# A change to a kernel

A Trainium2 kernel in raw Bass. Each change is traced through the code before it is run; then its result is given, and at the end why.

## The inputs

From the reference program:

~~~python
D_MODEL = 1024
BATCH = 1
SEQ = 128
DEPTH = 2
DEC_BATCH = 1
DEC_SEQ = 128
PAST_LEN = 128
GRID_W = 64
ROPE_BASE = 10000.0
HEAD_DIM = 64
A_HEADS = 6
A_KV_HEADS = 2
A_GROUP = A_HEADS // A_KV_HEADS
WINDOW = 128
WBLK = 128
B_HEADS = 4
NA_KH = 8
NA_KW = 16
C_HEADS = 6
C_Q_RANK = 256
C_KV_RANK = 128
C_NOPE = 64
C_ROPE = 32
C_V = 64
MIX_W = (A_HEADS + B_HEADS + C_HEADS) * HEAD_DIM
IN_WIDTHS = (A_HEADS * HEAD_DIM, A_KV_HEADS * HEAD_DIM, A_KV_HEADS * HEAD_DIM,
             B_HEADS * HEAD_DIM, B_HEADS * HEAD_DIM, B_HEADS * HEAD_DIM,
             C_Q_RANK, C_KV_RANK, C_ROPE)
IN_COLS = sum(IN_WIDTHS)
HEAD_SCALE = HEAD_DIM ** -0.5
C_SCALE = (C_NOPE + C_ROPE) ** -0.5
QBLK = 128
N_EXPERTS = 64
TOP_K = 6
MOE_GROUPS = 8
MOE_TOPK_GROUPS = 4
D_EXPERT = 256
D_SHARED = 256
ROUTED_SCALE = 2.5
MOE_BLK = 128
NEG = -1e30
EPS = 1e-6
kernel_name = "hybrid_dit_prefix_step"
~~~

The reference program's inputs, by name, type and shape:

~~~text
x_prompt: float32 [1, 128, 1024]
x_sample: float32 [1, 128, 1024]
cache_a_k: float32 [1, 2, 128, 2, 64]
cache_a_v: float32 [1, 2, 128, 2, 64]
cache_b_k: float32 [1, 2, 128, 4, 64]
cache_b_v: float32 [1, 2, 128, 4, 64]
cache_c_kv: float32 [1, 2, 128, 128]
cache_c_krope: float32 [1, 2, 128, 32]
c: float32 [1, 1024]
c_ctx: float32 [1024]
norm1_g: float32 [2, 1024]
norm2_g: float32 [2, 1024]
w_ada: float32 [2, 1024, 6144]
b_ada: float32 [2, 6144]
w_in: float32 [2, 1024, 1824]
a_sink: float32 [2, 6]
b_rpb: float32 [2, 4, 15, 31]
c_q_norm_g: float32 [2, 256]
c_w_uq: float32 [2, 256, 576]
c_kv_norm_g: float32 [2, 128]
c_w_ukv: float32 [2, 128, 768]
w_out: float32 [2, 1024, 1024]
router_w: float32 [2, 1024, 64]
router_bias: float32 [2, 64]
exp_w_gate: float32 [2, 64, 1024, 256]
exp_w_up: float32 [2, 64, 1024, 256]
exp_w_down: float32 [2, 64, 256, 1024]
sh_w_gate: float32 [2, 1024, 256]
sh_w_up: float32 [2, 1024, 256]
sh_w_down: float32 [2, 256, 1024]
final_norm_g: float32 [1024]
~~~

## The kernel

This version passes the check below. Parts that the changes do not touch are left out, as marked.

~~~python
from contextlib import ExitStack
import numpy as np
import concourse.bass as bass
from concourse import mybir
F32 = mybir.dt.float32
BF16 = mybir.dt.bfloat16
I32 = mybir.dt.int32
ALU = mybir.AluOpType
ACT = mybir.ActivationFunctionType
AX = mybir.AxisListType
P = 128
DEPTH, D, T = 2, 1024, 128
KD = D // P
NG = 2
HD, NH = 64, 16
A_H, A_KV, B_H, C_H = 6, 2, 4, 6
A_GROUP = A_H // A_KV
CQ, CKV, CR, CN = 256, 128, 32, 64
CD = CN + CR
WIDTHS = (A_H * HD, A_KV * HD, A_KV * HD, B_H * HD, B_H * HD, B_H * HD, CQ, CKV, CR)
OFF = [sum(WIDTHS[:i]) for i in range(len(WIDTHS) + 1)]
O_QA, O_KA, O_VA, O_QB, O_KB, O_VB, O_CQ, O_CKV, O_KR, IN_COLS = OFF
NZ = IN_COLS // 4
HEAD_SCALE = HD ** -0.5
C_SCALE = CD ** -0.5
GRID_W, NA_KH, NA_KW = 64, 8, 16
# ... lines 27 to 29 left out
E, TOP_K, GROUPS, TOP_G, DE = 64, 6, 8, 4, 256
# ... lines 31 to 50 left out
def chunk_loads():
    loads = []
    for i, (kind, u) in enumerate(ORDER):
        if i == LOOP:
            loads += [(part, -1, e) for part in PARTS for e in range(2)]
        loads += [(part, i, e) for part in PARTS for e in range(FEW[kind])]
    return loads
LOADS = chunk_loads()
LIGHT = min(u for kind, u in ORDER if kind == "Q")
# ... lines 60 to 65 stand in the diff
V_B, V_N1, V_N2, V_QG, V_C, V_F, V_ROWS = 0, 48, 56, 64, 66, 82, 90
C_ROT64, C_ROT32, C_MASK, C_ID, C_UP = 0, 64, 96, 224, 352
# ... lines 68 to 70 left out
    row, col = (t // GRID_W).astype(np.float32), (t % GRID_W).astype(np.float32)
    k = np.zeros((P, C_COLS), np.float32)
    for at, dim in ((C_ROT64, HD), (C_ROT32, CR)):
# ... lines 74 to 93 left out
    for kind, u in ORDER:
# ... lines 95 to 99 left out
def backbone(nc, I, consts, skew, rows, O):
    y_prompt, y_sample, new_ak, new_av, new_bk, new_bv, new_ckv, new_kr = O
    ctx = ExitStack()
    with ctx:
        def sb(name, shape, dt=F32):
            return ctx.enter_context(nc.sbuf_tensor(name, shape, dt))
        def carve(buf):
            at = [0]
            def view(shape, parts=P):
                n = int(np.prod(shape))
                v = buf[0:parts, at[0]:at[0] + n]
                at[0] += n
                assert at[0] <= buf.shape[1]
                if len(shape) == 1:
                    return v
                names = "abcd"[:len(shape)]
                return v.rearrange(f"p ({' '.join(names)}) -> p {' '.join(names)}", **dict(zip(names, shape)))
            return view
# ... lines 118 to 122 left out
        ht = sb("ht", [P, KD, NG * T])
        wide = sb("wide", [P, NG, D])
        z = sb("z", [P, NG, IN_COLS])
        h2 = z[:].rearrange("p t c -> p (t c)")[:, 0:NG * D].rearrange("p (t d) -> p t d", t=NG)
# ... lines 127 to 134 left out
        modl = sb("modl", [P, DEPTH, 48, NG])
# ... lines 136 to 140 left out
        shr = sb("shr", [P, NG * E])
        w_uq = sb("w_uq", [P, 2, C_H * CD])
        w_ukv = sb("w_ukv", [P, C_H * 2 * HD])
        w_router = sb("w_router", [P, KD, E])
        rbias = sb("rbias", [P, E])
        kvg = sb("kvg", [P, CKV])
        sink = sb("sink", [P, NH])
        nsink = sb("nsink", [P, NH])
        cache = sb("cache", [P, 2 * A_KV * HD + 2 * B_H * HD + CKV + CR])
# ... lines 150 to 164 stand in the diff
        cqt = lat([2, NG, T])
        ckvt = lat([KEYT, T])
        qc = lat([NG, C_H, CD])
        pt = carve(pt_buf)([2, 512])
        nmax = sb("nmax", [P, NH])
# ... lines 170 to 176 stand in the diff
        lg = route_view([NG, E])
        mask = route_view([NG, E])
        top8 = route_view([NG, GROUPS, 8])
        gsc = route_view([NG, GROUPS])
        g8 = route_view([NG, GROUPS])
# ... lines 182 to 219 left out
        x1g = kt_buf[:, 0:KD * NG * T].rearrange("p (c n) -> p c n", c=KD)
        row16, row1 = rdiag[0:16, 0, :], rdiag[0:1, 1, :]
        by_expert = ada_sb[0:E, 0:4 * T]
        beyond = rdiag[:].rearrange("p g n -> p (g n)")[0:E, 0:2 * T]
        ps = ctx.enter_context(nc.psum_tensor("ps", [P, 8, 512], F32))
        ident = tbl[:, C_ID:C_ID + P]
        xview = ps[:, 0:4, :].rearrange("p b (c n) -> p (b c) n", c=2)
        cache_ak, cache_av = cache[:, 0:128], cache[:, 128:256]
        cache_bk, cache_bv = cache[:, 256:512], cache[:, 512:768]
        cache_ckv, cache_kr = cache[:, 768:896], cache[:, 896:928]
# ... lines 230 to 232 left out
        ada_first = [1, 1 + len(ada_late[0])]
        ada_at = [[(2, 4, 5), (7, 8, 9)], [(4, 6, 8)]]
# ... lines 235 to 254 left out
        s_sp = sem("s_sp")
        s_set = sem("s_set")
# ... lines 257 to 264 stand in the diff
                 "tt", "sa", "y0", "y1", "ya", "yb", "added", "x2",
                 "htn", "fin", "fin_t", "fin_c", "cval")
        S = {n: sem("s_" + n) for n in names}
# ... lines 268 to 283 left out
        def landed(l, n):
            c = chunk_of(l, n)
            upto = [LOADS[j] for m in range(l) for j in range(len(LOADS)) if chunk_of(m, j) == c]
            upto += [LOADS[j] for j in range(n + 1) if chunk_of(l, j) == c]
# ... lines 288 to 297 stand in the diff
                return cache_av[:, o:o + HD] if key_tile == 2 else z[:, key_tile, O_VA + o:O_VA + o + HD]
            if h < A_H + B_H:
# ... lines 300 to 344 stand in the diff
            sp.dma_start(wide[:, 0, :], I["x_prompt"][0]).then_inc(s_x, 16)
            sp.dma_start(wide[:, 1, :], I["x_sample"][0]).then_inc(s_x, 16)
            for l in range(DEPTH):
                for lo, src in ((V_B, I["b_ada"][l].rearrange("(r p) -> r p", p=P)),
# ... lines 349 to 354 left out
                    sp.dma_start(vec_rows[lo:lo + src.shape[0], l, :], src).then_inc(s_vec, 16)
            done = 0
            for l in range(DEPTH):
                w_in, w_out = I["w_in"][l], I["w_out"][l]
                es = entries[l]
                for i, ent in enumerate(es):
                    q = slots[l][ent]
                    dst = ring[:, q, :]
# ... lines 363 to 448 left out
        def _(pool):
            def small_loads(l):
                for dst, src in ((w_uq[:], I["c_w_uq"][l].rearrange("(k p) n -> p k n", p=P)),
                                 (w_ukv[:], I["c_w_ukv"][l]),
# ... lines 453 to 459 stand in the diff
                                 (cache_bv, I["cache_b_v"][0, l].rearrange("t h d -> t (h d)")),
                                 (cache_ckv, I["cache_c_kv"][0, l]),
                                 (cache_kr, I["cache_c_krope"][0, l])):
                    pool.dma_start(dst, src).then_inc(s_small, 16)
            def bias_table(l):
                for h in range(B_H):
                    for r in range(3):
# ... lines 467 to 469 left out
                        src = I["b_rpb"][l, h, rr:rr + 1, :].to_broadcast([GRID_W, RPB_C])
                        pool.dma_start(out, src).then_inc(s_skew1, 16)
# ... lines 472 to 474 left out
            pool.memset(sink[:], NEG).then_inc(s_set, 1)
# ... lines 476 to 481 left out
            for l in range(DEPTH):
                pool.wait_ge(S["ms"], 2 * l + 1)
                pool.tensor_tensor(rs[:], ms[:], mhalf[:, 0:NG], ALU.pow).then_inc(S["rs"], 1)
                if l == 0:
                    pool.wait_ge(s_skew0, 16)
# ... lines 487 to 493 stand in the diff
                        src = bass.AP(skew.tensor, skew.offset + rr * BB + NA_KW - 1,
                                      [[BW, GRID_W], [3 * BB, B_H], [1, GRID_W]])
                        pool.dma_start(bias_b[r * GRID_W:(r + 1) * GRID_W, :, c * GRID_W:(c + 1) * GRID_W],
                                       src).then_inc(s_bias, 16)
                pool.wait_ge(S["stat_d"], l + 1)
                pool.tensor_tensor(rst[:], st[:], mhalf[:, 0:4], ALU.pow).then_inc(S["stat_r"], 1)
                pool.wait_ge(S["z_d"], 4 * l + 2)
# ... lines 501 to 504 left out
                pool.dma_start(new_kr[0, l], z[:, 0, O_KR:IN_COLS]).then_inc(s_out, 16)
                pool.wait_ge(S["lat_d"], l + 1)
                pool.dma_start(new_ckv[0, l], z[:, 0, O_CKV:O_KR]).then_inc(s_out, 16)
# ... lines 508 to 514 stand in the diff
                pool.wait_ge(s_shift, 16 * (l + 1))
                pool.wait_ge(s_out, 96 * (l + 1))
                for t in range(NG):
                    pool.wait_ge(S["h2_a"], 2 * l + t + 1)
                    pool.tensor_tensor(h2[:, t, :].rearrange("p (b c a) -> p c a b", b=KD, c=KD),
                                       wide[:, t, :].rearrange("p (c a b) -> p c a b", b=KD, c=KD),
                                       shift_rows.rearrange("p (c g a b) -> p g c a b", g=NG, b=KD, c=KD)[:, t],
                                       ALU.add).then_inc(S["h2"], 1)
# ... lines 523 to 533 left out
        def _(pe):
# ... lines 535 to 584 left out
            for l in range(DEPTH):
# ... lines 586 to 622 left out
                for i in range(KEYT):
                    src = cache_ckv if i == 2 else z[:, i, O_CKV:O_KR]
                    last = pe.transpose(ps[:, 1, i * T:(i + 1) * T], src, ident)
                last.then_inc(S["kcq_t"], 1)
                pe.wait_ge(S["z_d"], 4 * l + 4)
# ... lines 628 to 630 left out
                pe.wait_ge(S["kcq_c"], 2 * l + 2)
                half = C_H * CD // 2
                for t in range(NG):
                    for n in range(2):
                        for c in range(2):
# ... lines 636 to 673 stand in the diff
                    tiles = (0,) if t == 0 else (1, 2)
# ... lines 675 to 689 stand in the diff
                def weighted_values(n):
                    t, h0, nh = score_groups[n]
# ... lines 692 to 711 stand in the diff
                scores(1)
                for n in range(NSG):
                    if n == 5:
                        pe.wait_ge(S["row_c"], l + 1)
# ... lines 716 to 743 stand in the diff
                    for i, at in enumerate(ada_at[l]):
# ... lines 745 to 756 stand in the diff
                def norm2_of(k):
# ... lines 758 to 761 left out
                    pe.wait_ge(S["x1g"], KD * l + k + 1)
# ... lines 763 to 765 left out
                    if k == KD - 1:
                        last.then_inc(S["logit"], 1)
                for c in range(KD):
# ... lines 769 to 774 stand in the diff
                    last.then_inc(S["y_mm"], 1)
# ... lines 776 to 778 left out
                for t in range(NG):
# ... lines 780 to 782 left out
                    last.then_inc(S["h2_t"], 1)
# ... lines 784 to 966 left out
        def _(act):
            own = [0]
            def then(ins):
                own[0] += 1
                ins.then_inc(s_act, 1)
                act.wait_ge(s_act, own[0])
# ... lines 973 to 981 left out
            for l in range(DEPTH):
                mod = modl[:, l]
                squares(S["x2"] if l else S["xt_c"], 4 * (l - 1))
                if l == 0:
                    act.wait_ge(S["cols_c"], 1)
                    act.activation(ctanh[:].rearrange("p a b -> p (a b)"), colsl[:, 0, V_C:V_C + 2 * KD], ACT.Tanh,
                                   scale=0.5).then_inc(S["ctanh"], 1)
                act.wait_ge(S["hn"], 2 * l + 1)
                act.wait_ge(S["mod"], 2 * l + 1)
                for c in range(4, KD):
                    for g in range(NG):
                        last = act.activation(ht[:, c, g * T:(g + 1) * T], ht[:, c, g * T:(g + 1) * T], ACT.Identity,
                                              scale=gs1[:, c, g:g + 1], bias=mod[:, c, g:g + 1])
# ... lines 995 to 1002 left out
                for t in range(NG):
                    act.wait_ge(S["z_mm"] if t == 0 else S["win_mm"], l + 1 if t == 0 else NWIN * (l + 1))
                    act.activation(z[:, t, NZ:2 * NZ], ps[:, 4 * t + 1, 0:NZ], ACT.Copy).then_inc(S["z_a"], 1)
                act.wait_ge(S["lat_d"], l + 1)
                for t in range(NG):
                    act.activation(z[:, t, 3 * NZ:O_CQ], ps[:, 4 * t + 3, 0:O_CQ - 3 * NZ], ACT.Copy)
                    act.activation(z[:, t, O_KR:IN_COLS], ps[:, 4 * t + 3, O_KR - 3 * NZ:NZ], ACT.Copy)\
                        .then_inc(S["z_a"], 1)
# ... lines 1011 to 1020 stand in the diff
                    act.wait_ge(S["nmax"], NSG * l + n + 1)
                    if n >= 2:
                        act.wait_ge(S["p_t"], NSG * l + n - 1)
# ... lines 1024 to 1029 stand in the diff
                    if n >= 2:
                        act.wait_ge(S["pv"], NSG * l + n - 1)
# ... lines 1032 to 1054 stand in the diff
                    act.activation(wide[:, c // 4, o:o + 256], xt[:, c, :], ACT.Square).then_inc(S["sq"], 1)
                act.wait_ge(S["lg"], l + 1)
                act.activation(score[:].rearrange("p a b -> p (a b)"), lg[:].rearrange("p a b -> p (a b)"), ACT.Tanh,
                               scale=0.5).then_inc(S["rtanh"], 1)
                for t in range(NG):
                    act.wait_ge(S["h2_t"], 2 * l + t + 1)
                    act.activation(wide[:, t, :].rearrange("p (h n) -> p h n", h=2), ps[:, 2 + 2 * t:4 + 2 * t, :], ACT.Copy,
                                   scale=rs[:, t:t + 1]).then_inc(S["h2_a"], 1)
# ... lines 1063 to 1107 left out
        def _(dve):
            own = [0]
            def then(ins):
                own[0] += 1
                ins.then_inc(s_dve, 1)
                dve.wait_ge(s_dve, own[0])
# ... lines 1114 to 1155 left out
            def ada_add(n):
                al, third = ([ada_early] + ada_late[0] + ada_late[1])[n]
                dve.wait_ge(S["ada_t"], n + 1)
                lo = 16 * third
                dve.tensor_tensor(modl[:, al, lo:lo + 16, :].rearrange("p (q j) g -> p j q g", q=4),
                                  ps[:, 6, :].rearrange("p (j q r) -> p j q r", j=4, q=4)[:, :, :, 0:NG],
                                  colsl[:, al, V_B + lo:V_B + lo + 16].rearrange("p (q j) -> p j q", q=4).unsqueeze(3)
                                  .to_broadcast([P, 4, 4, NG]), ALU.add).then_inc(S["ada_add"], 1)
# ... lines 1164 to 1170 left out
            dve.wait_ge(S["ada_add"], 1)
            gains(0, gs1, 8, V_N1)
            done = xdone = 0
            for l in range(DEPTH):
# ... lines 1175 to 1179 left out
                norm(2 * l + 1, 5, gs1, 0, mod)
                dve.wait_ge(S["stat_a"], l + 1)
                dve.tensor_scalar(st[:, 0:2], st[:, 0:2], 1.0 / CQ, EPS, ALU.mult, ALU.add)
                dve.tensor_scalar(st[:, 2:4], st[:, 2:4], 1.0 / CKV, EPS, ALU.mult, ALU.add).then_inc(S["stat_d"], 1)
# ... lines 1184 to 1190 stand in the diff
                for t in range(NG):
                    dve.tensor_scalar(z[:, t, O_CQ:O_CKV], ps[:, 4 * t + 3, O_CQ - 3 * NZ:O_CKV - 3 * NZ],
                                      rst[:, t:t + 1], None, ALU.mult)
                    last = dve.scalar_tensor_tensor(z[:, t, O_CKV:O_KR],
# ... lines 1195 to 1205 left out
                dve.wait_ge(S["z_d"], 4 * l + 4)
                dve.wait_ge(S["z_a"], 4 * l + 4)
                def rotate(x, at, width, heads, signal=None):
                    cos = tbl[:, at:at + width].unsqueeze(1).to_broadcast([P, heads, width])
                    sin = tbl[:, at + width:at + 2 * width].unsqueeze(1).to_broadcast([P, heads, width])
                    tmp = [rtmp[:, i, 0:heads * width].rearrange("p (h w) -> p h w", h=heads) for i in range(4)]
                    dve.tensor_tensor(tmp[0], x[:, :, 0, :], cos, ALU.mult)
                    dve.tensor_tensor(tmp[1], x[:, :, 1, :], sin, ALU.mult)
                    dve.tensor_tensor(tmp[2], x[:, :, 1, :], cos, ALU.mult)
                    then(dve.tensor_tensor(tmp[3], x[:, :, 0, :], sin, ALU.mult))
                    dve.tensor_tensor(x[:, :, 0, :], tmp[0], tmp[1], ALU.subtract)
                    last = dve.tensor_tensor(x[:, :, 1, :], tmp[2], tmp[3], ALU.add)
                    if signal is None:
                        then(last)
# ... lines 1220 to 1226 stand in the diff
                                             .rearrange("p (t n) -> p t n", t=NG),
                                             cols[:, V_QG + c:V_QG + c + 1], None, ALU.mult)
# ... lines 1229 to 1297 stand in the diff
                    for g in range(NG):
                        o = (c // 4) * 256 + g * T
# ... lines 1300 to 1302 left out
                    last.then_inc(S["x1"], 1)
                    dve.wait_ge(S["x1"], KD * l + c + 1)
# ... lines 1305 to 1307 left out
                    last.then_inc(S["x1g"], 1)
# ... lines 1309 to 1449 left out
                    dve.tensor_copy(xexp[:, E:E + XU], urow[0:1, XU:2 * XU]).then_inc(S["more"], 1)
# ... lines 1451 to 1526 left out
def kernel(**inputs):
# ... lines 1528 to 1537 left out
    skew = nc.dram_tensor("skew", (B_H, 3, BB), F32, kind="Internal").ap()
# ... lines 1539 to 1543 left out
~~~

## The check

Each version is built for the chip and then run in the instruction-level simulator with its race detector on. The run must end, and the outputs must be finite and agree with the reference within bounds. A version can fail by a data race, a semaphore race, a deadlock, NaN or inf, wrong values, a read of memory that it has not written, or a refusal by the build. The simulator fills memory that was never written with NaN and refuses most reads of bytes that still belong to an earlier tile.

## Change 1, to the kernel above

~~~diff
--- before.py
+++ after.py
@@ -60,6 +60,9 @@
 PLACE = list(range(LIGHT)) + list(range(LIGHT + 2, E)) + [LIGHT, LIGHT + 1]
 KEYT = 3
 KH = A_KV + B_H + C_H
+PAIRS = A_GROUP + B_H // 2
+QSLOTS, KSLOTS = PAIRS + C_H, 1 + B_H // 2 + C_H
+TURN = (0, 1, 2, 11, 3, 4, 5, 10, 6, 13, 8, 15, 7, 12, 9, 14)
 BW = GRID_W + 2 * (NA_KW - 1)
 BB = 6144
 RPB_R, RPB_C = 2 * NA_KH - 1, 2 * NA_KW - 1
@@ -150,15 +153,15 @@
         bias_b = sb("bias_b", [P, B_H, T])
         st = sb("st", [P, 4])
         rst = sb("rst", [P, 4])
-        kc_buf = sb("kc_buf", [P, KEYT * C_H * CD])
+        route_buf = sb("route_buf", [P, KEYT * C_H * CD])
         vc_buf = sb("vc_buf", [P, KEYT * C_H * HD])
         heads = sb("heads", [P, 2 * CHUNK])
-        qt_buf, pr_buf, pt_buf = heads[:, 0:2048], heads[:, 2048:3072], heads[:, 3072:4096]
+        qt_buf, pt_buf = heads[:, 0:QSLOTS * NG * T], heads[:, QSLOTS * NG * T:QSLOTS * NG * T + 1024]
         kt_buf = sb("kt_buf", [P, KEYT * KH * T])
-        kc = carve(kc_buf)([KEYT, C_H, CD])
         vc = carve(vc_buf)([KEYT, C_H, HD])
-        qt = carve(qt_buf)([NH, T])
-        kt = carve(kt_buf)([KEYT, KH, T])
+        qt = carve(qt_buf)([QSLOTS, NG, T])
+        kt = carve(kt_buf)([KEYT, KSLOTS, T])
+        pr_buf = kt_buf[:, KEYT * KSLOTS * T:]
         pr = carve(pr_buf)([2, 512])
         rtmp = carve(pr_buf)([4, 256])
         lat = carve(ht[:].rearrange("p a b -> p (a b)"))
@@ -170,7 +173,7 @@
         sums = sb("sums", [P, NH])
         esink = sb("esink", [P, NH])
         rden = sb("rden", [P, NH])
-        route_view, plan_view = carve(kc_buf), carve(vc_buf)
+        route_view, plan_view = carve(route_buf), carve(vc_buf)
         score = route_view([NG, E])
         selv = route_view([NG, E])
         repl = route_view([NG, E])
@@ -257,8 +260,8 @@
         s_dve, s_act, s_pool = sem("s_dve"), sem("s_act"), sem("s_pool")
         names = ("xt_t", "xt_c", "vec_t", "cols_c", "ctanh", "csilu", "ada_mm", "ada_c", "ada_t", "ada_add", "win_mm", "mod", "sq", "ssq", "ms", "zl_mm", "rs", "rdiag", "rs_mm",
                  "hn", "ht_d", "ht_a", "z_mm", "z_d", "z_a", "stat_d", "stat_a", "stat_r", "lat_d", "kcq_t",
-                 "kcq_c", "qkv_mm", "qkv_c", "rope", "qk_t", "qk_d", "qk_a", "s_mm", "nmax", "prob", "p_t", "pt_c",
-                 "pv", "esum", "esink", "o", "o_t", "ot_c", "y_mm", "x1", "x1g", "h2_t", "h2_a", "h2", "row_t", "row_c", "shr_mm", "shr", "logit", "lg", "rtanh",
+                 "kcq_c", "qkv_mm", "qc_c", "v_mm", "v_c", "kn_mm", "kn_c", "rope", "qk_t", "qk_d", "qk_a", "s_mm", "nmax", "prob", "norm", "p_t", "pt_c",
+                 "pv", "ot_d", "ot_a", "y_mm", "x1", "x1g", "h2_t", "h2_a", "h2", "row_t", "row_c", "shr_mm", "shr", "logit", "lg", "rtanh",
                  "mask", "pos_mm", "cnt_mm", "key", "key_mm", "ohr", "exp_t", "exp_c", "xid_mm", "unit_mm", "nb", "cum_mm", "inr",
                  "one_t", "oneh", "ext_mm", "plan", "more", "we", "units", "sh_mm",
                  "sh_th", "sh_a", "sh_t", "sht_c", "sel", "sw", "ga", "gb", "xga", "xgb", "gl", "gu", "th", "a",
@@ -288,10 +291,11 @@
             return 16 * sum(i >= 0 for part, i, e in upto)
         def ada_count(ent):
             return [e for es in entries for e in es if e[0] == "ada"].index(ent) + 1
-        score_groups = [(0, h, 4) for h in range(0, NH, 4)] + [(1, h, 2) for h in range(0, NH, 2)]
+        score_groups = [(0, i, 4) for i in range(0, NH, 4)] + [(1, i, 2) for i in (0, 2, 4, 6, 8, 12, 10, 14)]
         NSG = len(score_groups)
-        def key_head(h):
-            return h // A_GROUP if h < A_H else h - A_H + A_KV
+        def has_sink(n):
+            t, h0, nh = score_groups[n]
+            return any(h < A_H for h in TURN[h0:h0 + nh])
         def value_of(h, key_tile):
             if h < A_H:
                 o = HD * (h // A_GROUP)
@@ -300,45 +304,48 @@
                 o = HD * (h - A_H)
                 return cache_bv[:, o:o + HD] if key_tile == 2 else z[:, key_tile, O_VB + o:O_VB + o + HD]
             return vc[:, key_tile, h - A_H - B_H, :]
-        def query_of(h, t):
+        def place_of(h):
             if h < A_H:
-                return z[:, t, O_QA + h * HD:O_QA + (h + 1) * HD]
+                j, a = divmod(h, A_GROUP)
+                return slice(HD * j, HD * (j + 1)), a, 0
             if h < A_H + B_H:
-                o = O_QB + (h - A_H) * HD
-                return z[:, t, o:o + HD]
-            return qc[:, t, h - A_H - B_H, :]
-        def key_of(kh, key_tile):
-            if kh < A_KV:
-                return cache_ak[:, kh * HD:(kh + 1) * HD] if key_tile == 2 else \
-                    z[:, key_tile, O_KA + kh * HD:O_KA + (kh + 1) * HD]
-            if kh < A_KV + B_H:
-                o = (kh - A_KV) * HD
-                return cache_bk[:, o:o + HD] if key_tile == 2 else z[:, key_tile, O_KB + o:O_KB + o + HD]
-            return kc[:, key_tile, kh - A_KV - B_H, :]
-        def dim_of(h):
-            return HD if h < A_H + B_H else CD
-        q_sets = [[("q", t, h) for h in range(0, NH, 4)] for t in range(NG)]
-        k_sets = [("k", kt_, h) for kt_ in range(KEYT) for h in range(0, KH, 4)]
-        NKQ = len(k_sets) + 4
-        QK_T = NKQ + 4
-        QK_D0, QK_A0 = (NKQ + 1) // 2, NKQ // 2
-        QK_D, QK_A = QK_D0 + 2, QK_A0 + 2
-        Q1_BANK = (0, 1, 6, 0)
-        def copy_heads(eng, sets, n, bank, on_act):
-            kind, i, h0 = sets[n]
-            first_c = A_H + B_H if kind == "q" else A_KV + B_H
-            runs = [(a, b) for a, b in ((h0, min(h0 + 4, first_c)), (max(h0, first_c), h0 + 4)) if a < b]
-            for a, b in runs:
-                wide_head = a >= first_c
-                d = CD if wide_head else HD
-                src = ps[0:d, bank, (a - h0) * T:(b - h0) * T].rearrange("p (h n) -> p h n", n=T)
-                dst = qt[0:d, a:b, :] if kind == "q" else kt[0:d, i, a:b, :]
-                scale = 1.0 if kind == "k" else (C_SCALE if wide_head else HEAD_SCALE)
-                if on_act:
-                    last = eng.activation(dst, src, ACT.Copy, scale=scale)
-                else:
-                    last = eng.tensor_scalar(dst, src, scale, None, ALU.mult)
-            last.then_inc(S["qk_a" if on_act else "qk_d"], 1)
+                a, j = divmod(h - A_H, 2)
+                return slice(HD * j, HD * (j + 1)), A_GROUP + a, 1 + a
+            c = h - A_H - B_H
+            return slice(0, CD), PAIRS + c, 1 + B_H // 2 + c
+        def pair_of(a, t):
+            o = a * P if a < A_GROUP else O_QB + (a - A_GROUP) * P
+            return z[:, t, o:o + P]
+        def key_pair(s, i):
+            if s == 0:
+                return cache_ak if i == 2 else z[:, i, O_KA:O_KA + P]
+            o = (s - 1) * P
+            return cache_bk[:, o:o + P] if i == 2 else z[:, i, O_KB + o:O_KB + o + P]
+        head_sets = [("kr", 0)] + [("k", i) for i in range(KEYT)] + [("q", a) for a in range(0, PAIRS, 2)] + \
+            [("c", h) for h in range(0, C_H, 2)]
+        NHS = len(head_sets)
+        QK_D, QK_A = (NHS + 1) // 2, NHS // 2
+        def copy_set(eng, n, on_act):
+            kind, i = head_sets[n]
+            bank = (n + 2) % 6
+            scale = 1.0
+            if kind == "kr":
+                dst = kt[CN:CD, :, 1 + B_H // 2:, :]
+                src = ps[CN:CD, bank, 0:KEYT * T].rearrange("p (i n) -> p i n", i=KEYT).unsqueeze(2)\
+                    .to_broadcast([CR, KEYT, C_H, T])
+            elif kind == "k":
+                dst = kt[:, i, 0:1 + B_H // 2, :]
+                src = ps[:, bank, 0:3 * T].rearrange("p (s n) -> p s n", s=3)
+            else:
+                d, at = (P, i) if kind == "q" else (CD, PAIRS + i)
+                scale = HEAD_SCALE if kind == "q" else C_SCALE
+                m = min(2, PAIRS - i) if kind == "q" else 2
+                dst = qt[0:d, at:at + m, :, :]
+                src = ps[0:d, bank, 0:m * NG * T].rearrange("p (s t n) -> p s t n", s=m, t=NG)
+            if on_act:
+                eng.activation(dst, src, ACT.Copy, scale=scale).then_inc(S["qk_a"], 1)
+            else:
+                eng.tensor_scalar(dst, src, scale, None, ALU.mult).then_inc(S["qk_d"], 1)
         @block.sync
         def _(sp):
             sp.dma_start(tbl[:], consts).then_inc(s_const, 16)
@@ -453,7 +460,9 @@
                                  (w_router[:], I["router_w"][l].rearrange("(k p) n -> p k n", p=P)),
                                  (rbias[:], I["router_bias"][l:l + 1, :].to_broadcast([P, E])),
                                  (kvg[:], I["c_kv_norm_g"][l:l + 1, :].to_broadcast([P, CKV])),
-                                 (sink[:, 0:A_H], I["a_sink"][l:l + 1, :].to_broadcast([P, A_H])),
+                                 (sink[:, 0:8].rearrange("p (j a) -> p j a", j=2)[:, :, 0:A_GROUP],
+                                  I["a_sink"][l:l + 1, :].rearrange("o (j a) -> o j a", j=2)
+                                  .to_broadcast([P, 2, A_GROUP])),
                                  (cache_ak, I["cache_a_k"][0, l].rearrange("t h d -> t (h d)")),
                                  (cache_av, I["cache_a_v"][0, l].rearrange("t h d -> t (h d)")),
                                  (cache_bk, I["cache_b_k"][0, l].rearrange("t h d -> t (h d)")),
@@ -487,7 +496,7 @@
                     bias_table(0)
                 pool.wait_ge(s_skew1, 16 * 12 * (l + 1))
                 if l:
-                    pool.wait_ge(S["o"], 2 * l)
+                    pool.wait_ge(S["nmax"], NSG * l)
                 for r in range(ROWS):
                     for c in range(ROWS):
                         rr = c - r + ROWS - 1
@@ -508,7 +517,7 @@
                 pool.wait_ge(S["row_c"], l + 1)
                 pool.dma_start(rows[0:1, :].rearrange("o (r n) -> (o r) n", r=16), row16).then_inc(s_rows, 16)
                 pool.wait_ge(s_rows, 16 * (l + 1))
-                pool.wait_ge(S["s_mm"], NSG * (l + 1))
+                pool.wait_ge(S["p_t"], NSG * (l + 1))
                 pool.dma_start(shift_rows, rows[0:1, :].to_broadcast([P, NG * D])).then_inc(s_shift, 16)
                 pool.wait_ge(S["ms"], 2 * l + 2)
                 pool.tensor_tensor(rs[:], ms[:], mhalf[:, 0:NG], ALU.pow).then_inc(S["rs"], 1)
@@ -636,38 +645,54 @@
                             last = pe.matmul(ps[:, 2 + 2 * t + n, 0:half], cqt[:, c, t, :],
                                              w_uq[:, c, n * half:(n + 1) * half], start=(c == 0), stop=(c == 1))
                     last.then_inc(S["qkv_mm"], 1)
+                by_head = w_ukv[:].rearrange("p (h s d) -> p h s d", s=2, d=HD)
                 for i in range(KEYT):
-                    b = 2 * i
-                    if i:
-                        pe.wait_ge(S["qkv_c"], 5 * l + i)
-                    for n in range(2):
-                        last = pe.matmul(ps[:, b + n, 0:384], ckvt[:, i, :], w_ukv[:, n * 384:(n + 1) * 384],
-                                         start=True, stop=True)
-                    last.then_inc(S["qkv_mm"], 1)
+                    pe.matmul(ps[:, (0, 1, 6)[i], 0:C_H * HD].rearrange("p (h d) -> p h d", d=HD), ckvt[:, i, :],
+                              by_head[:, :, 1, :], start=True, stop=True).then_inc(S["v_mm"], 1)
+                for c in range(C_H):
+                    if c in (0, 2):
+                        pe.wait_ge(S["qc_c"], 2 * l + c // 2 + 1)
+                    if c >= 4:
+                        pe.wait_ge(S["v_c"], 3 * l + c - 3)
+                    pe.matmul(ps[0:CN, (c + 2) % 6, 0:KEYT * T], by_head[:, c, 0, :],
+                              ckvt[:].rearrange("p i n -> p (i n)"), start=True, stop=True).then_inc(S["kn_mm"], 1)
                 ada_part(l, ada_late[l][0], 2)
-                sets = k_sets + q_sets[0] + q_sets[1]
-                pe.wait_ge(S["rope"], l + 1)
-                pe.wait_ge(S["qkv_c"], 5 * l + 5)
                 def head_set(n):
-                    kind, i, h0 = sets[n]
-                    if n >= 6:
-                        if n % 2 == 0:
-                            pe.wait_ge(S["qk_d"], QK_D * l + (n - 6) // 2 + 1)
-                        else:
-                            pe.wait_ge(S["qk_a"], QK_A * l + (n - 6) // 2 + 1)
-                    for j in range(4):
-                        if kind == "q":
-                            src, d = query_of(h0 + j, i), dim_of(h0 + j)
-                        else:
-                            src = key_of(h0 + j, i)
-                            d = HD if h0 + j < A_KV + B_H else CD
-                        last = pe.transpose(ps[0:d, n % 6, j * T:(j + 1) * T], src, ident)
+                    kind, i = head_sets[n]
+                    bank = (n + 2) % 6
+                    if n < 6:
+                        pe.wait_ge(S["kn_c"], C_H * l + n + 1)
+                    elif n % 2 == 0:
+                        pe.wait_ge(S["qk_d"], QK_D * l + (n - 6) // 2 + 1)
+                    else:
+                        pe.wait_ge(S["qk_a"], QK_A * l + (n - 6) // 2 + 1)
+                    if kind == "kr":
+                        for i in range(KEYT):
+                            src = cache[:, 768 + CKV - CN:928] if i == 2 else z[:, i, O_KR - CN:IN_COLS]
+                            last = pe.transpose(ps[0:CD, bank, i * T:(i + 1) * T], src, ident)
+                    elif kind == "k":
+                        for s in range(1 + B_H // 2):
+                            last = pe.transpose(ps[:, bank, s * T:(s + 1) * T], key_pair(s, i), ident)
+                    elif kind == "q":
+                        for a in range(i, min(i + 2, PAIRS)):
+                            for t in range(NG):
+                                o = ((a - i) * NG + t) * T
+                                last = pe.transpose(ps[:, bank, o:o + T], pair_of(a, t), ident)
+                    else:
+                        for h in range(i, i + 2):
+                            for t in range(NG):
+                                o = ((h - i) * NG + t) * T
+                                last = pe.transpose(ps[0:CD, bank, o:o + T], qc[:, t, h, :], ident)
                     last.then_inc(S["qk_t"], 1)
-                for n in range(NKQ):
+                pe.wait_ge(S["rope"], 2 * l + 1)
+                for n in range(NHS):
+                    if head_sets[n] == ("c", 0):
+                        pe.wait_ge(S["rope"], 2 * l + 2)
                     head_set(n)
-                pe.wait_ge(S["qk_d"], QK_D * l + QK_D0)
-                pe.wait_ge(S["qk_a"], QK_A * l + QK_A0)
+                pe.wait_ge(S["v_c"], 3 * l + 3)
                 ada_turn(ada_first[l])
+                pe.wait_ge(S["qk_d"], QK_D * (l + 1))
+                pe.wait_ge(S["qk_a"], QK_A * (l + 1))
                 def scores(n):
                     t, h0, nh = score_groups[n]
                     b = n % 2
@@ -675,15 +700,13 @@
                     if n >= 2:
                         pe.wait_ge(S["prob"], NSG * l + n - 1)
                     for j in range(nh):
-                        h = h0 + j
-                        d = dim_of(h)
-                        for m, i in enumerate(tiles):
-                            o = (j * len(tiles) + m) * T
-                            last = pe.matmul(ps[:, b, o:o + T], qt[0:d, h, :], kt[0:d, i, key_head(h), :],
-                                             start=True, stop=True)
+                        at, q, k = place_of(TURN[h0 + j])
+                        w = len(tiles) * T
+                        last = pe.matmul(ps[:, b, j * w:(j + 1) * w].rearrange("p (i n) -> p i n", n=T), qt[at, q, t, :],
+                                         kt[at, tiles[0]:tiles[-1] + 1, k, :], start=True, stop=True)
                     last.then_inc(S["s_mm"], 1)
                 def probs_by_key(n):
-                    pe.wait_ge(S["prob"], NSG * l + n + 1)
+                    pe.wait_ge(S["norm"], NSG * l + n + 1)
                     for j in range(4):
                         last = pe.transpose(ps[:, 2 + n % 2, j * T:(j + 1) * T], pr[:, n % 2, j * T:(j + 1) * T], ident)
                     last.then_inc(S["p_t"], 1)
@@ -692,20 +715,22 @@
                     tiles = (0,) if t == 0 else (1, 2)
                     pe.wait_ge(S["pt_c"], NSG * l + n + 1)
                     if n == 4:
-                        pe.wait_ge(S["o"], 2 * l + 1)
-                    for j in range(nh):
-                        h = h0 + j
-                        for m, i in enumerate(tiles):
+                        pe.wait_ge(S["ot_d"], 2 * l + 1)
+                    if n == 5:
+                        pe.wait_ge(S["ot_a"], 2 * l + 1)
+                    for m, i in enumerate(tiles):
+                        for j in range(nh):
+                            h = TURN[h0 + j]
                             o = (j * len(tiles) + m) * T
-                            last = pe.matmul(ps[:, 4 + h // 8, (h % 8) * HD:(h % 8 + 1) * HD],
-                                             pt[:, n % 2, o:o + T], value_of(h, i),
+                            last = pe.matmul(ps[HD * (h % 2):HD * (h % 2 + 1), 4 + h // 8, h // 2 % 4 * T:(h // 2 % 4 + 1) * T],
+                                             value_of(h, i), pt[:, n % 2, o:o + T],
                                              start=(m == 0), stop=(m == len(tiles) - 1))
                     last.then_inc(S["pv"], 1)
                 def shift_row():
-                    pe.transpose(ps[0:16, 3, 0:P], modl[:, l, 24:24 + KD, :].rearrange("p c g -> p (c g)"), ident)
+                    pe.transpose(ps[0:16, 6, 0:P], modl[:, l, 24:24 + KD, :].rearrange("p c g -> p (c g)"), ident)
                     for g in range(NG):
                         for c in range(KD):
-                            last = pe.matmul(ps[0:1, 3, P + g * E:P + (g + 1) * E], modl[:, l, 24 + c, g:g + 1],
+                            last = pe.matmul(ps[0:1, 6, P + g * E:P + (g + 1) * E], modl[:, l, 24 + c, g:g + 1],
                                              w_router[:, c, :], start=(c == 0), stop=(c == KD - 1))
                     last.then_inc(S["row_t"], 1)
                 scores(0)
@@ -716,28 +741,13 @@
                         pe.matmul(ps[:, 6, 0:NG * E], ones[0:1, :], row1, start=True, stop=True)\
                             .then_inc(S["shr_mm"], 1)
                     probs_by_key(n)
-                    if n + 2 < 4:
+                    if n + 2 < NSG:
                         scores(n + 2)
-                    if n >= 1 and n != 4:
-                        weighted_values(n - 1)
                     if n == 3:
-                        weighted_values(3)
                         pe.wait_ge(S["ada_add"], ada_first[l] + 1)
                         shift_row()
-                        for m in range(4):
-                            kind, i, h0 = q_sets[1][m]
-                            if m == 3:
-                                pe.wait_ge(S["qk_d"], QK_D * l + QK_D0 + 1)
-                            for j in range(4):
-                                last = pe.transpose(ps[0:dim_of(h0 + j), Q1_BANK[m], j * T:(j + 1) * T],
-                                                    query_of(h0 + j, i), ident)
-                            last.then_inc(S["qk_t"], 1)
-                        pe.wait_ge(S["qk_d"], QK_D * (l + 1))
-                        pe.wait_ge(S["qk_a"], QK_A * (l + 1))
-                        scores(4)
-                        scores(5)
-                    if n >= 4 and n + 2 < NSG:
-                        scores(n + 2)
+                    if n >= 1:
+                        weighted_values(n - 1)
                     for i, at in enumerate(ada_at[l]):
                         if n == at[-1] + 2:
                             ada_turn(ada_first[l] + 1 + i)
@@ -745,12 +755,7 @@
                         if n in at:
                             ada_part(l, ada_late[l][1 + i], at.index(n))
                 weighted_values(NSG - 1)
-                for t in range(NG):
-                    pe.wait_ge(S["o"], 2 * l + t + 1)
-                    for c in range(KD):
-                        last = pe.transpose(xview[:, c, t * T:(t + 1) * T], wide[:, t, c * P:(c + 1) * P], ident)
-                last.then_inc(S["o_t"], 1)
-                pe.wait_ge(S["ot_c"], 2 * l + 2)
+                pe.wait_ge(S["ot_d"], 2 * l + 2)
                 pe.wait_ge(S["ada_add"], ada_first[l] + len(ada_late[l]))
                 for i in range(2):
                     pe.wait_ge(s_ring[slots[l][("out", i)]], ring_count(l, ("out", i)))
@@ -769,6 +774,8 @@
                     if c >= 4:
                         pe.wait_ge(S["x1"], KD * l + c - 3)
                     for k in range(KD):
+                        if (c, k) == (0, 4):
+                            pe.wait_ge(S["ot_a"], 2 * l + 2)
                         w = ring[:, slots[l][("out", k // 4)], (k % 4) * D + c * P:(k % 4) * D + (c + 1) * P]
                         last = pe.matmul(ps[:, 4 + c % 4, (c // 4) * 256:(c // 4) * 256 + 256], w, ht[:, k, :],
                                          start=(k == 0), stop=(k == KD - 1))
@@ -1011,10 +1018,14 @@
                 act.wait_ge(S["kcq_t"], 2 * l + 2)
                 act.activation(ckvt[:].rearrange("p a b -> p (a b)"), ps[:, 1, 0:KEYT * T], ACT.Copy)\
                     .then_inc(S["kcq_c"], 1)
-                sets = k_sets + q_sets[0] + q_sets[1]
-                for n in range(1, NKQ, 2):
-                    act.wait_ge(S["qk_t"], QK_T * l + n + 1)
-                    copy_heads(act, sets, n, n % 6, True)
+                for c in range(C_H):
+                    act.wait_ge(S["kn_mm"], C_H * l + c + 1)
+                    act.activation(kt[0:CN, :, 1 + B_H // 2 + c, :],
+                                   ps[0:CN, (c + 2) % 6, 0:KEYT * T].rearrange("p (i n) -> p i n", i=KEYT), ACT.Copy)\
+                        .then_inc(S["kn_c"], 1)
+                for n in range(1, NHS, 2):
+                    act.wait_ge(S["qk_t"], NHS * l + n + 1)
+                    copy_set(act, n, True)
                 def probs(n):
                     t, h0, nh = score_groups[n]
                     w = 512 // nh
@@ -1024,6 +1035,8 @@
                     for j in range(nh):
                         last = act.activation(pr[:, n % 2, j * w:(j + 1) * w], ps[:, n % 2, j * w:(j + 1) * w], ACT.Exp,
                                               bias=nmax[:, h0 + j:h0 + j + 1], accum_out=sums[:, h0 + j:h0 + j + 1])
+                    if has_sink(n):
+                        last = act.activation(esink[:, h0:h0 + nh], esink[:, h0:h0 + nh], ACT.Exp)
                     last.then_inc(S["prob"], 1)
                 def key_copy(n):
                     act.wait_ge(S["p_t"], NSG * l + n + 1)
@@ -1032,23 +1045,20 @@
                     act.activation(pt[:, n % 2, :], ps[:, 2 + n % 2, :], ACT.Copy).then_inc(S["pt_c"], 1)
                 for n in range(NSG):
                     if n == 4:
-                        key_copy(3)
-                        act.wait_ge(S["esum"], 2 * l + 1)
-                        act.activation(esink[:], esink[:], ACT.Exp).then_inc(S["esink"], 1)
                         act.wait_ge(S["row_t"], l + 1)
-                        act.activation(row16, ps[0:16, 3, 0:P], ACT.Copy)
-                        act.activation(row1, ps[0:1, 3, P:2 * P], ACT.Copy).then_inc(S["row_c"], 1)
-                        for m in range(1, 4, 2):
-                            act.wait_ge(S["qk_t"], QK_T * l + NKQ + m + 1)
-                            copy_heads(act, sets, NKQ + m, Q1_BANK[m], True)
+                        act.activation(row16, ps[0:16, 6, 0:P], ACT.Copy)
+                        act.activation(row1, ps[0:1, 6, P:2 * P], ACT.Copy).then_inc(S["row_c"], 1)
                     probs(n)
-                    if n >= 1 and n != 4:
+                    if n >= 1:
                         key_copy(n - 1)
+                    if n == 5:
+                        act.wait_ge(S["pv"], NSG * l + 4)
+                        act.activation(ht[:, 4:8, 0:T], ps[:, 5, :].rearrange("p (c n) -> p c n", n=T), ACT.Copy)\
+                            .then_inc(S["ot_a"], 1)
                 key_copy(NSG - 1)
-                act.wait_ge(S["esum"], 2 * l + 2)
-                act.activation(esink[:], esink[:], ACT.Exp).then_inc(S["esink"], 1)
-                act.wait_ge(S["o_t"], l + 1)
-                act.activation(ht[:, 4:8, :], xview[:, 4:8, :], ACT.Copy).then_inc(S["ot_c"], 1)
+                act.wait_ge(S["pv"], NSG * (l + 1))
+                act.activation(ht[:, 4:8, T:2 * T], ps[:, 5, :].rearrange("p (c n) -> p c n", n=T), ACT.Copy)\
+                    .then_inc(S["ot_a"], 1)
                 for c in range(KD):
                     act.wait_ge(S["x1"], KD * l + c + 1)
                     o = (c % 4) * 256
@@ -1184,7 +1194,11 @@
                 dve.wait_ge(s_small, 16 * 12 * (l + 1))
                 dve.tensor_scalar(nsink[:], sink[:], -1.0, None, ALU.mult)
                 def move_z(t, n):
-                    dve.tensor_copy(z[:, t, n * NZ:(n + 1) * NZ], ps[:, 4 * t + n, 0:NZ]).then_inc(S["z_d"], 1)
+                    if n == 0:
+                        dve.tensor_copy(z[:, t, 0:O_KA].rearrange("p (a j d) -> p a j d", j=A_KV, d=HD),
+                                        ps[:, 4 * t, 0:O_KA].rearrange("p (j a d) -> p a j d", j=A_KV, d=HD))
+                    lo = O_KA if n == 0 else n * NZ
+                    dve.tensor_copy(z[:, t, lo:(n + 1) * NZ], ps[:, 4 * t + n, lo - n * NZ:NZ]).then_inc(S["z_d"], 1)
                 dve.wait_ge(S["z_mm"], l + 1)
                 move_z(0, 0)
                 dve.wait_ge(S["stat_r"], l + 1)
@@ -1220,7 +1234,8 @@
                     else:
                         last.then_inc(signal, 1)
                 rotate(z[:, 1, 0:O_VA].rearrange("p (h s w) -> p h s w", s=2, w=32), C_ROT64, 32, A_H + A_KV)
-                rotate(z[:, 1, O_KR:IN_COLS].rearrange("p (h s w) -> p h s w", s=2, w=16), C_ROT32, 16, 1)
+                rotate(z[:, 1, O_KR:IN_COLS].rearrange("p (h s w) -> p h s w", s=2, w=16), C_ROT32, 16, 1,
+                       S["rope"])
                 dve.wait_ge(S["kcq_t"], 2 * l + 1)
                 for c in range(2):
                     last = dve.tensor_scalar(cqt[:, c, :, :], ps[:, 0, c * 256:(c + 1) * 256]
@@ -1229,69 +1244,72 @@
                 last.then_inc(S["kcq_c"], 1)
                 half = C_H * CD // 2
                 for t in range(NG):
-                    dve.wait_ge(S["qkv_mm"], 5 * l + t + 1)
+                    dve.wait_ge(S["qkv_mm"], 2 * l + t + 1)
                     dve.tensor_copy(qc[:, t, :, :].rearrange("p (a h) d -> p a (h d)", a=2),
-                                    ps[:, 2 + 2 * t:4 + 2 * t, 0:half]).then_inc(S["qkv_c"], 1)
+                                    ps[:, 2 + 2 * t:4 + 2 * t, 0:half]).then_inc(S["qc_c"], 1)
                 for i in range(KEYT):
-                    b = 2 * i
-                    dve.wait_ge(S["qkv_mm"], 5 * l + i + 3)
-                    for n in range(2):
-                        src = ps[:, b + n, 0:384].rearrange("p (h d) -> p h d", d=2 * HD)
-                        dve.tensor_copy(kc[:, i, 3 * n:3 * n + 3, 0:CN], src[:, :, 0:CN])
-                        dve.tensor_copy(vc[:, i, 3 * n:3 * n + 3, :], src[:, :, CN:])
-                    kr = cache_kr if i == 2 else z[:, i, O_KR:IN_COLS]
-                    dve.tensor_copy(kc[:, i, :, CN:CD], kr.unsqueeze(1).to_broadcast([P, C_H, CR]))\
-                        .then_inc(S["qkv_c"], 1)
-                dve.wait_ge(S["qkv_c"], 5 * l + 2)
+                    dve.wait_ge(S["v_mm"], 3 * l + i + 1)
+                    dve.tensor_copy(vc[:, i, :, :].rearrange("p h d -> p (h d)"), ps[:, (0, 1, 6)[i], 0:C_H * HD])\
+                        .then_inc(S["v_c"], 1)
+                dve.wait_ge(S["qc_c"], 2 * l + 2)
+                dve.wait_ge(S["rope"], 2 * l + 1)
                 rotate(qc[:, 1, :, CN:CD].rearrange("p h (s w) -> p h s w", s=2), C_ROT32, 16, C_H,
                        S["rope"])
                 ada_copy(ada_first[l])
-                sets = k_sets + q_sets[0] + q_sets[1]
-                for n in range(0, NKQ, 2):
-                    dve.wait_ge(S["qk_t"], QK_T * l + n + 1)
-                    copy_heads(dve, sets, n, n % 6, False)
+                for n in range(0, NHS, 2):
+                    dve.wait_ge(S["qk_t"], NHS * l + n + 1)
+                    copy_set(dve, n, False)
                 def maxima(n):
                     t, h0, nh = score_groups[n]
                     w = 512 // nh
                     dve.wait_ge(S["s_mm"], NSG * l + n + 1)
                     b = ps[:, n % 2, :].rearrange("p (h w) -> p h w", h=nh)
-                    if t == 1 and A_H <= h0 < A_H + B_H:
-                        then(dve.tensor_tensor(b[:, :, 0:T], b[:, :, 0:T], bias_b[:, h0 - A_H:h0 - A_H + nh, :], ALU.add))
-                    then(dve.tensor_reduce(nmax[:, h0:h0 + nh], b, AX.X, ALU.max, negate=True))
-                    dve.tensor_tensor(nmax[:, h0:h0 + nh], nmax[:, h0:h0 + nh], nsink[:, h0:h0 + nh], ALU.min)\
-                        .then_inc(S["nmax"], 1)
-                def finish(t):
-                    dve.wait_ge(S["prob"], NSG * l + (4 if t == 0 else NSG))
-                    dve.wait_ge(S["nmax"], NSG * l + (4 if t == 0 else NSG))
-                    dve.tensor_tensor(esink[:], sink[:], nmax[:], ALU.add).then_inc(S["esum"], 1)
-                    dve.wait_ge(S["esink"], 2 * l + t + 1)
-                    then(dve.tensor_tensor(sums[:], sums[:], esink[:], ALU.add))
-                    then(dve.reciprocal(rden[:], sums[:]))
-                    dve.wait_ge(S["pv"], NSG * l + (4 if t == 0 else NSG))
-                    dve.tensor_tensor(wide[:, t, :].rearrange("p (b h d) -> p b h d", b=2, d=HD),
-                                      ps[:, 4:6, :].rearrange("p b (h d) -> p b h d", d=HD),
-                                      rden[:].rearrange("p (b h) -> p b h", b=2).unsqueeze(3)
-                                      .to_broadcast([P, 2, 8, HD]), ALU.mult).then_inc(S["o"], 1)
+                    for j in range(nh):
+                        h = TURN[h0 + j]
+                        if t == 1 and A_H <= h < A_H + B_H:
+                            then(dve.tensor_tensor(b[:, j, 0:T], b[:, j, 0:T], bias_b[:, h - A_H, :], ALU.add))
+                    at = slice(h0, h0 + nh)
+                    if not has_sink(n):
+                        dve.tensor_reduce(nmax[:, at], b, AX.X, ALU.max, negate=True).then_inc(S["nmax"], 1)
+                        return
+                    then(dve.tensor_reduce(nmax[:, at], b, AX.X, ALU.max, negate=True))
+                    then(dve.tensor_tensor(nmax[:, at], nmax[:, at], nsink[:, at], ALU.min))
+                    dve.tensor_tensor(esink[:, at], sink[:, at], nmax[:, at], ALU.add).then_inc(S["nmax"], 1)
+                def normalise(n):
+                    t, h0, nh = score_groups[n]
+                    at = slice(h0, h0 + nh)
+                    dve.wait_ge(S["prob"], NSG * l + n + 1)
+                    if has_sink(n):
+                        then(dve.tensor_tensor(sums[:, at], sums[:, at], esink[:, at], ALU.add))
+                    then(dve.reciprocal(rden[:, at], sums[:, at]))
+                    p = pr[:, n % 2, :].rearrange("p (h w) -> p h w", h=nh)
+                    dve.tensor_tensor(p, p, rden[:, at].unsqueeze(2).to_broadcast([P, nh, 512 // nh]), ALU.mult)\
+                        .then_inc(S["norm"], 1)
+                def values_out(t):
+                    dve.wait_ge(S["pv"], NSG * l + (4 if t == 0 else 10))
+                    dve.tensor_copy(ht[:, 0:4, t * T:(t + 1) * T], ps[:, 4, :].rearrange("p (c n) -> p c n", n=T))\
+                        .then_inc(S["ot_d"], 1)
                 ada_add(ada_first[l])
                 for n in range(NSG):
-                    if n == 4:
-                        finish(0)
-                        for m in range(0, 4, 2):
-                            dve.wait_ge(S["qk_t"], QK_T * l + NKQ + m + 1)
-                            copy_heads(dve, sets, NKQ + m, Q1_BANK[m], False)
                     maxima(n)
+                    if n:
+                        normalise(n - 1)
+                    if n == 5:
+                        values_out(0)
                     if n == 5:
                         dve.wait_ge(S["shr_mm"], l + 1)
                         dve.tensor_copy(shr[:], ps[:, 6, 0:NG * E]).then_inc(S["shr"], 1)
                     for i, at in enumerate(ada_at[l]):
                         if n == at[-1] + 1:
                             ada_copy(ada_first[l] + 1 + i)
-                        if n == at[-1] + 2:
+                        if n == at[-1] + 3:
                             ada_add(ada_first[l] + 1 + i)
-                finish(1)
+                normalise(NSG - 1)
+                values_out(1)
+                for i, at in enumerate(ada_at[l]):
+                    if at[-1] + 3 >= NSG:
+                        ada_add(ada_first[l] + 1 + i)
                 dve.wait_ge(S["ada_add"], ada_first[l] + len(ada_late[l]))
-                dve.wait_ge(S["o_t"], l + 1)
-                dve.tensor_copy(ht[:, 0:4, :], xview[:, 0:4, :]).then_inc(S["ot_c"], 1)
                 gains(l, gs2, 32, V_N2)
                 for c in range(KD):
                     dve.wait_ge(S["y_mm"], KD * l + c + 1)
~~~

### Trace

1. Hunks in order.
 - Constants: PAIRS=3+2=5, QSLOTS=11, KSLOTS=9, and TURN.
 - Buffers: `kc_buf` becomes `route_buf` and `kc` goes. `qt` is [11,2,128], `pt` follows it in `heads`, `kt` is [3,9,128], and `pr`/`rtmp` take the tail of `kt_buf`.
 - Names: new qc_c, v_mm, v_c, kn_mm, kn_c, norm, ot_d, ot_a. Removed qkv_c, esum, esink, o, o_t, ot_c.
 - Helpers: `place_of`, `pair_of`, `key_pair`, `head_sets`, `copy_set`.
 - Pool: sink layout, bias wait on nmax, shift wait on p_t.
 - PE: v into banks 0/1/6, kn into banks (c+2)%6, 10 head sets, packed scores, transposed PV into banks 4/5, row work in bank 6, the output transposes removed.
 - ACT and DVE: matching copies, `normalise`, `values_out`, ada_add moved to +3.

2. Sizes. `qt` takes 11*256=2816 columns and `pt` 1024, so 3840 of `heads`; the old `pt` slice ended at 4096. `kt` takes 3*9*128=3456 of 3*12*128=4608, leaving 1152 against the 1024 that `pr` or `rtmp` needs. The `carve` assert holds and nothing grows.

3. Head permutation. `move_z` n=0 copies (j a d) into (a j d) for columns 0:384, then 384:456 from the same bank. Pair a holds head a at columns 0:64 and head 3+a at 64:128. `place_of(4)` gives j=1, a=1, partitions 64:128, slot 1, key slot 0, whose upper half is kv head 1. Rotation acts on 64-wide heads, so order is immaterial. Head 8 of B: a=1, j=0, query slot 4, key slot 2, matching `O_QB+(a-3)*P` and `(s-1)*P`.

4. C keys. kn gives [64,384] per head into kt[0:64,:,3+c,:]. The kr set transposes 96 columns starting at O_KR-64, so the rope part lands on partitions 64:96 and is broadcast to six slots. For the cache, 768+128-64=832 to 928 is again 96 columns. `by_head[:, :, 1, :]` matches the old `src[:, :, CN:]`.

5. Are banks free for v and kn? Banks 0 and 1 held cqt and ckvt, and `pe.wait_ge(S["kcq_c"], 2 * l + 2)` covers both copies. Bank 6 held z tile 1 part 2, freed by z_d 4l+4. kn c=0,1 (banks 2,3) wait qc_c 2l+1; c=2,3 (banks 4,5) wait 2l+2; c=4 and 5 wait v_c 3l+1 and 3l+2. All four cases have a wait.

6. Head sets. n=0..5 use banks 2,3,4,5,0,1 after kn_c 6l+n+1. n=6 waits qk_d 1 (n=0), n=7 qk_a 1 (n=1), n=8 qk_d 2, n=9 qk_a 2. Five copies fall to each engine, as QK_D=QK_A=5. n=7 is ("c",0) and waits rope 2l+2. DVE increments rope for kr before waiting 2l+1 and reusing `rtmp`, so the scratch is not overwritten early.

7. Scores and row tiles. The Trainium skill's PSUM page says writes of different row tiles into one bank at once collide. Does a group mix partitions 0:64 with 64:128? TURN groups are (0,1,2,11), (3,4,5,10), (6,13,8,15), (7,12,9,14): A/B heads are all low, all high, all low, all high, and the C heads use 96 rows from partition 0, overlapping both tiles. The t=1 pairs are subsets of these. Reuse of a bank waits prob of n-2. No group holds two disjoint row tiles.

8. PV accumulation. The loop is now m outside, j inside, so two groups are open at once. A start clears a bank × the written quadrants. Pairs: (0,1), (3,4), (8,15), (9,14) differ in parity, hence in partition half; (2,11), (5,10), (6,13), (7,12) differ in bank (and parity). No clear hits an open partner. For t=0 there is one m only. Output head h sits at partitions 64*(h%2), bank 4+h//8, column block (h//2)%4, which is exactly chunk h//2 of `ht`.

9. Draining banks 4/5. Group 4 (heads 0,1) writes bank 4 only, after ot_d 2l+1; group 5 first touches bank 5, after ot_a 2l+1. At the end, starts (…,8,12,10,14) give n=8 (6,13), n=9 (7,12), n=10 (8,15), n=11 (9,14). `values_out(1)` waits pv 10, when heads 0..7 are done; the last two groups write only bank 5. ACT waits pv 12. y_mm c=0 writes bank 4 after ot_d 2l+2 and reaches chunk 4 only after ot_a 2l+2; bank 5 comes later. `ht` was lat storage, and its readers precede the scores on PE.

10. Softmax ring. DVE at trip n: maxima(n), normalise(n-1). PE trip 0: probs_by_key(0) waits norm 1, which needs maxima(1), with scores(1) already issued. Trip 4: norm 5 comes in DVE trip 5 after maxima(5), whose scores went out in PE trip 3. Last: norm 12 is `normalise(NSG - 1)`. Overwriting `pr` waits p_t n-1. Overwriting bank 2+n%2 follows pt_c n-1, met in weighted_values(n-2). The cycle advances.

11. Trip 5 deadlock question. DVE values_out(0) waits pv 4, issued at PE trip 4 before any ot wait. shr_mm is issued at the start of PE trip 5 after row_c, which ACT gives in trip 4 from row_t of PE trip 3. PE's weighted_values(4) then finds ot_d. ACT trip 5 needs p_t 5 and pv 4 only. No cycle is present.

12. Bank 6 and ada. ada_turn(first) follows v_c 3l+3; shift_row follows its ada_add; shr follows row_c. Layer 0 turns fall at PE trips 7 and 11, copies at DVE 6 and 10, adds at 8 and after the loop (12≥12). Layer 1: turn 10, copy 9, add 11. Turn 7 needs norm 8 first, produced in DVE trip 8 ahead of the add. The shr read precedes the DVE copy at trip 6; `ada_turn`'s own waits are in left-out lines.

13. Sink and statistics. The DMA writes positions 0,1,2,4,5,6, matching TURN; 3 and 7 keep NEG, giving exp 0. Groups 2, 3 and 8 to 11 have no sink head and skip esink. nmax, sums and rden columns rewritten by n=4 belong to group 0, finished through prob and norm. Bias reads end before nmax 12, so the new Pool wait covers them.

14. Shift wait. p_t 12 covers `pr` as well as the earlier score reads of `kt`; `shift_rows` is placed in left-out lines. The gates of weight loads into `heads` are also left out.

15. No fault follows from the printed lines. The riskiest new access is the two-group PV accumulation sharing banks 4/5, closed by the parity and bank split of `ps[HD * (h % 2):..., 4 + h // 8, ...]` with TURN, and by `S["pv"], NSG * l + (4 if t == 0 else 10)` for the drain. The forecast is a pass, with remaining doubt in hidden aliasing.

Verdict before the run: it passes the check (chance of passing: 80 in 100).

### Result

The version passed the check. It also gave the right result on a Trainium2 chip.

## Why change 1 passed

A near version failed with a data race:

~~~text
PsumBankConflict: PSUM bank conflict (core 0): PE WRITE(ps) and the earlier PE WRITE(ps) both use PSUM bank 0, partitions 0-31, and nothing orders them: the earlier instruction is PE instruction #242 and engine PE is only synchronized with PE instructions through #237. PSUM collision: two Tensor Engine matmuls from different row tiles (stationary operands at SBUF partitions 0 and 64, tiling mode 64x128) write the same PSUM bank quadrant (partitions 0-127 and 0-127) without ordering. The PE array runs different row tiles of one tiling mode concurrently; on trn2 this is NRT error 1004 (PSUM_COLLISION) at 4 or more fp32 columns per matmul and silently wrong sums at 1-2 columns.
[cut]
~~~

From that version to this one:

~~~diff
--- before.py
+++ after.py
@@ -63,5 +63,5 @@
 PAIRS = A_GROUP + B_H // 2
 QSLOTS, KSLOTS = PAIRS + C_H, 1 + B_H // 2 + C_H
-TURN = (0, 1, 2, 11, 3, 4, 5, 10, 6, 13, 7, 12, 8, 15, 9, 14)
+TURN = (0, 1, 2, 11, 3, 4, 5, 10, 6, 13, 8, 15, 7, 12, 9, 14)
 BW = GRID_W + 2 * (NA_KW - 1)
 BB = 6144
@@ -292,5 +292,5 @@
         def ada_count(ent):
             return [e for es in entries for e in es if e[0] == "ada"].index(ent) + 1
-        score_groups = [(0, i, 4) for i in range(0, NH, 4)] + [(1, i, 2) for i in range(0, NH, 2)]
+        score_groups = [(0, i, 4) for i in range(0, NH, 4)] + [(1, i, 2) for i in (0, 2, 4, 6, 8, 12, 10, 14)]
         NSG = len(score_groups)
         def has_sink(n):
@@ -1287,5 +1287,5 @@
                         .then_inc(S["norm"], 1)
                 def values_out(t):
-                    dve.wait_ge(S["pv"], NSG * l + (3 if t == 0 else 10))
+                    dve.wait_ge(S["pv"], NSG * l + (4 if t == 0 else 10))
                     dve.tensor_copy(ht[:, 0:4, t * T:(t + 1) * T], ps[:, 4, :].rearrange("p (c n) -> p c n", n=T))\
                         .then_inc(S["ot_d"], 1)
@@ -1295,5 +1295,5 @@
                     if n:
                         normalise(n - 1)
-                    if n == 4:
+                    if n == 5:
                         values_out(0)
                     if n == 5:
@@ -1303,8 +1303,11 @@
                         if n == at[-1] + 1:
                             ada_copy(ada_first[l] + 1 + i)
-                        if n == at[-1] + 2:
+                        if n == at[-1] + 3:
                             ada_add(ada_first[l] + 1 + i)
                 normalise(NSG - 1)
                 values_out(1)
+                for i, at in enumerate(ada_at[l]):
+                    if at[-1] + 3 >= NSG:
+                        ada_add(ada_first[l] + 1 + i)
                 dve.wait_ge(S["ada_add"], ada_first[l] + len(ada_late[l]))
                 gains(l, gs2, 32, V_N2)
~~~

The riskiest place is the packed score matmuls. Heads 0, 1, 2, 6 and 8 have operands at partitions 0:64, and heads 3, 4, 5, 7 and 9 at 64:128. All matmuls of one group write `ps[:, n % 2, ...]` with no wait between them.

The rule comes from the message and the Trainium skill's PSUM page: TensorE writes from different row tiles of one mode into the same bank and quadrant collide. Queue order does not prevent it.

The near `TURN` put (6, 13, 7, 12) in group 2, bank 0. The message names no heads. Its bank 0 and stationary partitions 0 and 64 in mode 64x128 make heads 6 and 7 the likely pair.

This version's `TURN` gives (6, 13, 8, 15) and (7, 12, 9, 14), so no group holds both row tiles. The next group in the same bank first waits for `prob` of group n-2.

The order `(0, 2, 4, 6, 8, 12, 10, 14)` keeps heads 6 and 7 in the first ten groups, as the `pv` 10 wait needs. For t=0 head 7 now comes in group 3, hence `pv` 4. Its increment follows `norm` 5, which DVE gives in trip 5. By the code, a `pv` 4 wait left at `n == 4` would deadlock; not run.

The trace in hindsight. The forecast was right. Step 7 decided it: it asked about row tiles in one bank and checked all four `TURN` groups. Step 15 ranks the PV accumulation as riskiest, but the near run failed at score writes, likely those of heads 6 and 7. One step has false words: step 11, "needs p_t 5 and pv 4 only". `probs(5)` also waits for `nmax` at NSG*l+6, which `maxima(5)` gives before `values_out(0)`, so its conclusion holds. Steps 12 and 14 left `ada_turn`'s waits, the place of `shift_rows` and the load gates into `heads` to left-out lines. The pass shows no race there in the simulator, and the chip run gave the right result.

To carry over. When heads are packed two to a 128-partition tile, list the start partition of every matmul operand in each group that shares a PSUM bank, and keep the two 64-row tiles that write the same bank in groups separated by a wait or an explicit drain. After reordering the groups, recount every semaphore value that stands for "these heads are done".
